# A change to a kernel

A Trainium2 kernel in Tile. Each change is traced through the code before it is run; then its result is given, and at the end why.

## The inputs

From the reference program:

~~~python
D_MODEL = 1024
BATCH = 1
SEQ = 256
DEPTH = 2
N_MIXERS = 4
RMS_EPS = 1e-6
D_FF = ((8 * D_MODEL // 3 + 255) // 256) * 256
DA_HEAD_DIM = 64
DA_HEADS = D_MODEL // (2 * DA_HEAD_DIM)
DA_QBLOCK = 128
RT_HEADS = 4
RT_KEY_DIM = D_MODEL // RT_HEADS
RT_VAL_DIM = 2 * RT_KEY_DIM
RT_CHUNK = 128
SG_WIDTH = 3 * D_MODEL
SG_GROUPS = 8
SG_CHUNK = 128
LRU_WIDTH = ((4 * D_MODEL // 3 + 255) // 256) * 256
LRU_BLOCK = 128
LRU_BLOCKS = LRU_WIDTH // LRU_BLOCK
CONV_WIDTH = 4
RG_C = 8.0
kernel_name = "hybrid_interleaved_macaron_trunk"
~~~

The reference program's inputs, by name, type and shape:

~~~text
x: float32 [1, 256, 1024]
ffn1_norm: float32 [2, 1024]
ffn1_w_in: float32 [2, 1024, 5632]
ffn1_w_out: float32 [2, 2816, 1024]
mix_norm: float32 [2, 1024]
ffn2_norm: float32 [2, 1024]
ffn2_w_in: float32 [2, 1024, 5632]
ffn2_w_out: float32 [2, 2816, 1024]
da_w_in: float32 [1, 1024, 3072]
da_q_gain: float32 [1, 64]
da_k_gain: float32 [1, 64]
da_lambda: float32 [1, 4, 64]
da_subln: float32 [1, 128]
da_w_out: float32 [1, 1024, 1024]
rt_w_in: float32 [1, 1024, 6144]
rt_subln: float32 [1, 4, 512]
rt_w_out: float32 [1, 2048, 1024]
sg_w_in: float32 [0, 1024, 6144]
sg_v_gain: float32 [0, 3072]
sg_w_s: float32 [0, 8, 128, 128]
sg_b_s: float32 [0, 8, 128]
sg_w_out: float32 [0, 3072, 1024]
lr_w_in: float32 [0, 1024, 3072]
lr_conv_w: float32 [0, 4, 1536]
lr_conv_b: float32 [0, 1536]
lr_w_a: float32 [0, 12, 128, 128]
lr_b_a: float32 [0, 1536]
lr_w_x: float32 [0, 12, 128, 128]
lr_b_x: float32 [0, 1536]
lr_lambda: float32 [0, 1536]
lr_w_out: float32 [0, 1536, 1024]
~~~

## The kernel

This version passes the check below.

~~~python
import math
from contextlib import ExitStack
import numpy as np
import concourse.bass as bass
import concourse.tile as tile
from concourse import mybir
from concourse.masks import make_identity
from concourse._compat import with_exitstack
F32 = mybir.dt.float32
F32R = mybir.dt.float32r
BF16 = mybir.dt.bfloat16
AF = mybir.ActivationFunctionType
ALU = mybir.AluOpType
AX = mybir.AxisListType
P = 128
D = 1024
T = 256
NT = T // P
KD = D // P
FF = 2816
EPS = 1e-6
DA_H = 8
DH = 64
RT_H = 4
DV = 512
LAM_INIT = 0.8 - 0.6 * math.exp(0.0)
FAR = 1e30
ROOT_D = 32.0
TAIL = 2
C_DIST = 0
C_DEC = 384
C_END = C_DEC + RT_H * 384
def constants():
    c = np.zeros((P, C_END), np.float32)
    p = np.arange(P)[:, None]
    k = np.arange(T)[None, :]
    for off, n, q0 in ((0, P, 0), (P, T, P)):
        d = (q0 + p) - k[:, :n]
        c[:, C_DIST + off : C_DIST + off + n] = np.where(d >= 0, d, FAR)
    for h in range(RT_H):
        log_g = math.log(1.0 - 2.0 ** (-5.0 - h))
        d = k - p
        dec = np.where(d >= 0, np.exp(np.maximum(d, 0) * log_g), 0.0) / 16.0
        at = C_DEC + h * 384
        c[:, at : at + T] = dec
        c[:, at + T : at + 384] = dec[:, :P]
    return c
class Flow:
    SOON = 300
    def __init__(self):
        self.now, self.tasks, self.n = 0.0, [], 0
        self.urgent, self.idle = 0, lambda: None
        self.free = {"DVE": 0.0, "ACT": 0.0}
    def spawn(self, gen):
        task = {"gen": gen, "due": self.now, "done": False, "n": self.n}
        self.n += 1
        self.tasks.append(task)
        self.step(task)
        return task
    def step(self, task):
        try:
            task["due"] = self.now + next(task["gen"])
        except StopIteration:
            task["done"] = True
            self.tasks.remove(task)
    def tick(self, ns):
        self.now += ns
        while due := [t for t in self.tasks if t["due"] <= self.now]:
            self.step(min(due, key=lambda t: (t["due"], t["n"])))
        if not self.urgent:
            self.idle()
    def wait(self, until):
        while self.now < until:
            self.tick(min(200, until - self.now))
    def join(self, *tasks):
        for task in tasks:
            while not task["done"]:
                self.step(task)
    def charge(self, engine, ns):
        self.free[engine] = max(self.now, self.free[engine]) + ns
    def behind(self, engine, until):
        self.free[engine] = max(self.free[engine], until)
    def soon(self, at, by=0):
        return at <= self.now + self.SOON + by
class Timed:
    def __init__(self, flow, key, engine, fixed, each):
        self.flow, self.key, self.engine, self.fixed, self.each = flow, key, engine, fixed, each
    def __getattr__(self, name):
        issue = getattr(self.engine, name)
        def call(*args, **kw):
            n = max(math.prod(x.shape[1:]) for x in args if hasattr(x, "shape"))
            self.flow.charge(self.key, self.fixed + self.each * n)
            return issue(*args, **kw)
        return call
class Weights:
    RAW, PARTS = 6, 4
    def __init__(self, nc, vec, sca, pool, flow):
        self.nc, self.vec, self.sca, self.pool, self.flow = nc, vec, sca, pool, flow
        self.loads, self.specs = [], []
        self.raws, self.ready, self.parts, self.ends = [], [], [], []
        self.live = self.taken = self.freed = self.lent = 0
        self.landed = 0.0
        self.todo, self.rounded = [], []
        flow.idle = self.paced
    def add(self, src, shape, pieces=1, then=None):
        self.loads.append((src, shape, pieces, then))
        return len(self.loads) - 1
    def part(self, raw, pieces=1, first=None, then=None, frees=None):
        self.specs.append((raw, pieces, first, then, (raw,) if frees is None else frees))
    def cols(self, w, c0, n, k0=0, nk=KD, pieces=1):
        src = w[k0 * P : (k0 + nk) * P, c0 : c0 + n].rearrange("(k p) c -> p k c", p=P)
        self.part(self.add([src], [nk, n], pieces), pieces)
    def pair(self, w, c0, c1, n, k0, nk, pieces=1, then=None):
        src = [
            w[k0 * P : (k0 + nk) * P, c : c + n].rearrange("(k p) c -> p k c", p=P) for c in (c0, c1)
        ]
        return self.add(src, [nk, 2 * n], pieces, then)
    def rows(self, w, k0):
        src = w[k0 * P : (k0 + 2) * P, :].rearrange("(k p) c -> p k c", p=P)
        self.part(self.add([src], [2, w.shape[1]]))
    def seven(self, w, ci, cj, n):
        b22 = self.pair(w, *cj, n, 4, 4)
        b12 = self.pair(w, *cj, n, 0, 4, then=(b22 + 1, b22))
        b11 = self.pair(w, *ci, n, 0, 4)
        b21 = self.pair(w, *ci, n, 4, 4)
        self.part(b11, then=(b11, b12), frees=())
        yield
        self.part(b12, frees=())
        yield
        self.part(b21, frees=())
        yield
        self.part(b11, frees=())
        yield
        self.part(b12, first=(b12, b11, b21, ALU.add), frees=(b12, b21))
        yield
        self.part(b11, first=(b11, b11, b22, ALU.subtract))
        yield
        self.part(b22)
        yield
    def load(self, most=1000):
        while len(self.raws) < min(len(self.loads), most) and self.live < self.RAW - self.lent:
            i = len(self.raws)
            parts, shape, pieces, then = self.loads[i]
            raw = self.pool.tile([P] + shape, F32, tag="raw", name=f"raw{i}", bufs=self.RAW)
            n = shape[0] // pieces
            c = shape[-1] // len(parts)
            for k in range(0, shape[0], n):
                for j, part in enumerate(parts):
                    self.nc.sync.dma_start(
                        raw[:, k : k + n, j * c : (j + 1) * c], part[:, k : k + n, :]
                    )
            self.landed = max(self.landed, self.flow.now + 2000) + 1.5 * math.prod(shape)
            self.raws.append(raw)
            self.ready.append(self.landed)
            self.live += 1
            if then:
                self.dma_sum(*then)
    def dma_sum(self, to, by):
        self.nc.gpsimd.dma_start(self.raws[to], self.raws[by], accum_op=ALU.add)
        self.ready[to] = max(self.ready[to], self.ready[by], self.flow.now) + 9000
    def lend(self, name, dtype, shape):
        self.lent += 1
        return self.pool.tile([P] + shape, dtype, tag="raw", name=name, bufs=self.RAW)
    def give_back(self):
        self.lent -= 1
    def haste(self):
        return 2000 * max(0, 3 - (len(self.parts) - len(self.rounded) - self.taken))
    def can_round(self, forced=False):
        if self.todo:
            return True
        i = len(self.parts)
        if i >= min(len(self.specs), self.freed + self.PARTS):
            return False
        self.load()
        raw, _, first, _, _ = self.specs[i]
        need = [raw] if first is None else [raw, *first[1:3]]
        if max(need) >= len(self.raws):
            return False
        return forced or (
            all(self.flow.soon(self.ready[n]) for n in need)
            and (first is None or self.flow.soon(self.flow.free["DVE"], self.haste()))
        )
    def round(self):
        flow = self.flow
        if not self.todo:
            i = len(self.parts)
            raw, pieces, first, _, _ = self.specs[i]
            if first is not None:
                to, a, b, op = first
                flow.behind("DVE", max(self.ready[a], self.ready[b]))
                self.vec.tensor_tensor(self.raws[to], self.raws[a], self.raws[b], op)
                self.ready[to] = flow.free["DVE"]
            shape = self.loads[raw][1]
            hi = self.pool.tile([P] + shape, F32R, tag="hi", name=f"hi{i}", bufs=self.PARTS)
            lo = self.pool.tile([P] + shape, F32R, tag="lo", name=f"lo{i}", bufs=self.PARTS)
            n = shape[0] // pieces
            self.todo = [(i, slice(k, k + n)) for k in range(0, shape[0], n)]
            self.parts.append((hi, lo))
            self.ends.append(0)
        i, ks = self.todo.pop(0)
        raw = self.specs[i][0]
        flow.behind("ACT", self.ready[raw])
        self.sca.copy(self.parts[i][0][:, ks, :], self.raws[raw][:, ks, :])
        self.rounded.append((i, ks, not self.todo, flow.free["ACT"]))
    def remain(self):
        i, ks, last, end = self.rounded.pop(0)
        hi, lo = self.parts[i]
        raw, _, _, then, frees = self.specs[i]
        self.flow.behind("DVE", end)
        self.vec.tensor_tensor(
            lo[:, ks, :], self.raws[raw][:, ks, :], hi[:, ks, :], ALU.subtract
        )
        if last:
            self.ends[i] = self.flow.free["DVE"]
            if then:
                self.ready[then[0]] = max(self.ready[then[0]], self.ends[i])
                self.dma_sum(*then)
            for raw in frees:
                self.raws[raw] = None
                self.live -= 1
            self.load()
    def paced(self):
        flow = self.flow
        while True:
            by = self.haste()
            if self.rounded and flow.soon(self.rounded[0][3]) and flow.soon(flow.free["DVE"], by):
                self.remain()
            elif len(self.rounded) < 2 and flow.soon(flow.free["ACT"], by) and self.can_round():
                self.round()
            else:
                return
    def take(self):
        i = self.taken
        while len(self.ends) <= i or not self.ends[i]:
            if len(self.parts) > i and not (self.todo and self.todo[0][0] == i):
                self.remain()
            else:
                assert self.can_round(True)
                self.round()
        self.taken += 1
        self.flow.wait(self.ends[i] - 400)
        return self.parts[i]
    def free(self, n=1):
        self.freed += n
def issued(tc):
    return tc.nc.cur_bb.bb.instructions
def keep_order(tc, start, *engines):
    before = {}
    dep = mybir.DependencyInfo(mybir.DependencyClass.NoSync, mybir.DependencyReason.DATA)
    for ins in issued(tc)[start:]:
        if engines and ins.engine not in engines:
            continue
        if ins.engine in before:
            tc.add_manual_dep(ins, before[ins.engine], dep, reason="order")
        before[ins.engine] = ins.name
@with_exitstack
def trunk_kernel(ctx: ExitStack, tc: tile.TileContext, io, out: bass.AP):
    nc = tc.nc
    const = ctx.enter_context(tc.tile_pool(name="const", bufs=1))
    wpool = ctx.enter_context(tc.tile_pool(name="wpool", bufs=4))
    act = ctx.enter_context(tc.tile_pool(name="act", bufs=1))
    blkp = ctx.enter_context(tc.tile_pool(name="blkp", bufs=9))
    work = ctx.enter_context(tc.tile_pool(name="work", bufs=2))
    small = ctx.enter_context(tc.tile_pool(name="small", bufs=4))
    psum = ctx.enter_context(tc.tile_pool(name="psum", bufs=8, space=bass.MemoryType.PSUM))
    flow = Flow()
    vec = Timed(flow, "DVE", nc.vector, 160, 1.04)
    sca = Timed(flow, "ACT", nc.scalar, 190, 0.85)
    wts = Weights(nc, vec, sca, wpool, flow)
    def bank(name):
        return psum.tile([P, 512], F32, tag="ps", name=name)
    def blk(name, dtype, shape):
        return blkp.tile([P] + shape, dtype, tag="blk", name=name)
    h = [act.tile([P, D], F32, tag=f"h{t}", name=f"h{t}") for t in range(NT)]
    def load_x(t):
        for n in range(2):
            ns = slice(n * 512, (n + 1) * 512)
            nc.sync.dma_start(h[t][:, ns], io["x"][0, t * P : (t + 1) * P, ns])
    g_row = blk("g_row", F32, [D])[0:1, :]
    nc.sync.dma_start(g_row, io["ffn1_norm"][0:1, :])
    load_x(0)
    ident = const.tile([P, P], F32, name="ident")
    make_identity(nc, ident)
    half = const.tile([P, 8], F32, name="half")
    vec.memset(half, -0.5)
    ones = const.tile([1, P], F32, name="ones")
    vec.memset(ones, 1.0)
    PAIRS = {"a": (2, 3), "b": (5, 6), "c": (8, 9)}
    ITEMS = (
        "u0 u1 a a o0 a a o1 a u4 a o2 a b b o3 b b o4 b u7 b o5 b c c o6 c c o7 c c u10 c o8"
    ).split()
    def plan_ffn(w_in, w_out):
        first = not wts.specs
        cols = lambda j: (j * 256, FF + j * 256)
        pairs = {p: wts.seven(w_in, cols(i), cols(j), 256) for p, (i, j) in PAIRS.items()}
        for item in ITEMS:
            if item in pairs:
                next(pairs[item])
                continue
            j = int(item[1:])
            if item[0] == "u":
                for i in range(2):
                    pieces = (4, 2)[i] if first and j == 0 else 1
                    wts.part(wts.pair(w_in, *cols(j), 256, 4 * i, 4, pieces), pieces)
            else:
                wts.rows(w_out, 2 * j)
        for c in range(FF // 256 - TAIL, FF // 256):
            wts.rows(w_out, 2 * c)
    def plan_tokens(w, c0):
        for i in range(2):
            wts.cols(w, c0, 512, 4 * i, 4)
    plan_ffn(io["ffn1_w_in"][0], io["ffn1_w_out"][0])
    w = io["da_w_in"][0]
    for c0 in (0, D, 512, D + 512, 2 * D, 2 * D + 512):
        plan_tokens(w, c0)
    for c in range(KD // 2):
        wts.rows(io["da_w_out"][0], 2 * c)
    plan_ffn(io["ffn2_w_in"][0], io["ffn2_w_out"][0])
    plan_ffn(io["ffn1_w_in"][1], io["ffn1_w_out"][1])
    w = io["rt_w_in"][0]
    for hd in range(RT_H):
        plan_tokens(w, 2 * D + hd * DV)
        wts.cols(w, hd * 256, 256)
        wts.cols(w, D + hd * 256, 256)
        plan_tokens(w, 2 * D + RT_H * DV + hd * DV)
    for c in range(RT_H * DV // 256):
        wts.rows(io["rt_w_out"][0], 2 * c)
    plan_ffn(io["ffn2_w_in"][1], io["ffn2_w_out"][1])
    def mm(ps, lhsT, rhs, start, stop, more=False):
        nc.tensor.matmul(ps, lhsT=lhsT, rhs=rhs, start=start, stop=stop, skip_group_check=more)
        flow.tick(7 + rhs.free_size() / 2.4 if lhsT.dtype == F32R else 7 + rhs.free_size() / 0.6)
    xn = [None]
    def mm_tokens(ps, t, part, k0, nk, first, last):
        hi, lo = part
        for k in range(nk):
            xh = xn[0][:, k0 + k, t * P : (t + 1) * P]
            xl = xn[0][:, k0 + k, T + t * P : T + (t + 1) * P]
            mm(ps, xh, hi[:, k, :], first and k == 0, False)
            mm(ps, xl, hi[:, k, :], False, False)
            mm(ps, xh, lo[:, k, :], False, last and k == nk - 1)
    def mm_product(ps, left, part, more=False):
        hi, lo = part
        for k in range(KD // 2):
            lh, ll = left(k)
            mm(ps, lh, hi[:, k, :], k == 0 and not more, False, more)
            mm(ps, ll, hi[:, k, :], False, False, more)
            mm(ps, lh, lo[:, k, :], False, k == KD // 2 - 1, more)
        wts.free()
    def mm_cols(ps, part, c):
        hi, lo = part
        cs = slice(c * P, (c + 1) * P)
        for k in range(KD):
            both = [
                (ps, hi[:, k, cs], xn[0][:, k, :], k == 0, k == KD - 1),
                (ps[:, :T], lo[:, k, cs], xn[0][:, k, :T], False, False),
            ]
            for args in reversed(both) if k == KD - 1 else both:
                mm(*args)
    def transposes(name, src, n):
        pt = bank(name)
        for j in range(n):
            nc.tensor.transpose(pt[:, j * P : (j + 1) * P], src[:, j * P : (j + 1) * P], ident)
        flow.now += 115 * n
        return pt
    def proj_tokens(each, before=(None, None)):
        ws = [wts.take() for _ in range(2)]
        for t in range(NT):
            if before[t] is not None:
                flow.join(before[t])
            ps = bank(f"pj{flow.n}_{t}")
            for i, part in enumerate(ws):
                mm_tokens(ps, t, part, 4 * i, 4, i == 0, i == 1)
                if t == NT - 1:
                    wts.free()
            each(t, ps)
    def split_to(hi, lo, src):
        sca.copy(hi, src)
        flow.behind("DVE", flow.free["ACT"])
        vec.tensor_tensor(lo, src, hi, ALU.subtract)
    def sum_halves(out_ap, ps, name):
        rest = work.tile([P, T], F32, tag="hh", name=f"rest_{name}", bufs=4)
        sca.copy(rest, ps[:, T:])
        flow.behind("DVE", flow.free["ACT"])
        vec.tensor_tensor(out_ap, ps[:, :T], rest, ALU.add)
    def load_gain(src, scale=1.0, n=D, tag="gain"):
        g = work.tile([P, n], F32, tag=tag, name=f"g{flow.n}_{src.tensor.name}", bufs=1)
        nc.sync.dma_start(g, src.partition_broadcast(P))
        if scale != 1.0:
            vec.tensor_scalar_mul(g, g, scale)
        return g
    ssp = {}
    def square_half(t, n, name):
        if n == 0:
            ssp[t] = small.tile([P, 2], F32, tag=f"ssp{t}", name=f"ssp_{name}{t}", bufs=2)
        junk = work.tile([P, 512], BF16, tag="junk", name=f"junk_{name}{t}{n}", bufs=1)
        sca.activation(
            junk,
            h[t][:, n * 512 : (n + 1) * 512],
            AF.Square,
            scale=1.0 / ROOT_D,
            accum_out=ssp[t][:, n : n + 1],
        )
    def inv_rms(ss_ap, n, name):
        r = small.tile([P, n], F32, tag=f"r{n}", name=f"r_{name}")
        nc.gpsimd.tensor_tensor(r, ss_ap, half[:, :n], ALU.pow)
        return r
    def new_xn(name):
        return act.tile([P, KD, 2 * T], F32R, tag="xn", name=f"xn_{name}")
    xs = {}
    def norm_transpose(t, dst, gain, name, sums=None):
        v = small.tile([P, 1], F32, tag="ssv", name=f"v_{name}{t}")
        vec.tensor_scalar(v, ssp[t][:, 0:1], ssp[t][:, 1:2], EPS, ALU.add, ALU.add)
        r = inv_rms(v, 1, f"{name}{t}")
        x = xs[t] = blk(f"xs_{name}{t}", F32, [2, 512])
        for n in range(2):
            sl = slice(n * 512, (n + 1) * 512)
            vec.scalar_tensor_tensor(x[:, n, :], h[t][:, sl], r, gain[n], ALU.mult, ALU.mult)
        yield 3200
        for n in range(2):
            pt = transposes(f"pt_{name}{t}{n}", x[:, n, :], 4)
            split_to(
                dst[:, n * 4 : n * 4 + 4, t * P : (t + 1) * P],
                dst[:, n * 4 : n * 4 + 4, T + t * P : T + (t + 1) * P],
                pt.rearrange("p (k c) -> p k c", c=P),
            )
            if n == 0:
                yield 600
        if t == NT - 1:
            flow.urgent -= 1
            if sums is not None:
                sums.append(flow.spawn(sums_transpose(sums, name)))
    def sums_transpose(sums, name):
        x0, x1 = xs[0], xs[1]
        yield 500
        ab = blk(f"ab_{name}", F32, [2, 512])
        cd = blk(f"cd_{name}", F32, [2, 512])
        vec.tensor_tensor(ab[:, 0, :], x1[:, 1, :], x1[:, 0, :], ALU.subtract)
        vec.scalar_tensor_tensor(
            ab[:, 1, :], ab[:, 0, :], -1.0, x0[:, 0, :], ALU.mult, ALU.subtract
        )
        vec.tensor_tensor(cd[:, 0, :], x0[:, 0, :], x1[:, 0, :], ALU.subtract)
        vec.scalar_tensor_tensor(
            cd[:, 1, :], x0[:, 1, :], -1.0, ab[:, 1, :], ALU.mult, ALU.subtract
        )
        for i, src in ((2, cd), (1, ab), (0, ab), (3, cd)):
            yield max(1000, flow.free["DVE"] - flow.now + 500)
            pt = transposes(f"ps_{name}{i}", src[:, i % 2, :], 4)
            s = blk(f"sum_{name}{i}", F32R, [2, 4, P])
            split_to(s[:, 0], s[:, 1], pt.rearrange("p (k c) -> p k c", c=P))
            sums[i] = s
    class OutProj:
        def __init__(self, nk, src, coef, name, gain, last=False, sums=None):
            self.nk, self.src, self.coef, self.name = nk, src, coef, name
            self.gain, self.last, self.sums = gain, last, sums
            self.ys = None
        def mms(self, t, c0, n, c, part):
            hi, lo = part
            y = self.ys[t, c0 // 512][:, c0 % 512 : c0 % 512 + n]
            for k in range(2):
                kk = 2 * c + k
                ah, al = self.src(kk)
                ah, al = ah[:, t * P : (t + 1) * P], al[:, t * P : (t + 1) * P]
                cs = slice(c0, c0 + n)
                more = self.last and (t, c0 // 512) == (NT - 1, 1)
                mm(y, ah, hi[:, k, cs], kk == 0, False, more)
                mm(y, al, hi[:, k, cs], False, False, more)
                mm(y, ah, lo[:, k, cs], False, kk == self.nk - 1, more)
        def chunk(self, c):
            if self.ys is None:
                self.ys = {
                    (t, i): bank(f"y_{self.name}{t}{i}") for t in range(NT) for i in range(2)
                }
            part = wts.take()
            for t in range(NT):
                for i in range(2):
                    self.mms(t, i * 512, 512, c, part)
            wts.free()
        def finish(self):
            name, last = self.name, self.last
            pieces = [[(0, 512), (512, 512)] for _ in range(NT)]
            if last:
                pieces[-1][1:] = [(512, 256), (768, 256)]
            tails = [wts.take() for _ in range(TAIL)]
            tasks = []
            if not last:
                xn[0] = new_xn(name)
            for t in range(NT):
                for c0, n in pieces[t]:
                    if not last and (t, c0) == (0, 512):
                        flow.urgent += 1
                    for i, part in enumerate(tails):
                        self.mms(t, c0, n, self.nk // 2 - TAIL + i, part)
                        if t == NT - 1 and c0 + n == D:
                            wts.free()
                    cs = slice(c0, c0 + n)
                    y = self.ys[t, c0 // 512][:, c0 % 512 : c0 % 512 + n]
                    vec.scalar_tensor_tensor(
                        h[t][:, cs], y, self.coef, h[t][:, cs], ALU.mult, ALU.add
                    )
                    if last:
                        nc.sync.dma_start(out[0, t * P : (t + 1) * P, cs], h[t][:, cs])
                    else:
                        square_half(t, c0 // 512, name)
                if not last:
                    halves = [self.gain[:, :512], self.gain[:, 512:]]
                    tasks.append(
                        flow.spawn(norm_transpose(t, xn[0], halves, name, self.sums))
                    )
            return tasks
    def out_proj(nk, src, coef, name, gain, sums=None):
        y = OutProj(nk, src, coef, name, gain, sums=sums)
        for c in range(nk // 2 - TAIL):
            y.chunk(c)
        return y.finish()
    def new_sums():
        return [None] * 4
    def ffn(name, before, sums, next_gain, next_sums=None, last=False):
        hT, done, ends = {}, {}, {}
        def gate(tag, src, sign=1.0):
            s = work.tile([P, 256], F32, tag="s", name=f"s_{tag}")
            sca.activation(s, src[:, :256], AF.Silu, scale=sign)
            flow.behind("DVE", flow.free["ACT"])
            g = work.tile([P, 256], F32, tag="hh", name=f"g_{tag}", bufs=4)
            if sign == 1.0:
                vec.tensor_tensor(g, src[:, 256:], s, ALU.mult)
            else:
                vec.scalar_tensor_tensor(g, src[:, 256:], sign, s, ALU.mult, ALU.mult)
            return g, flow.free["DVE"]
        def finish_unit(j, gs):
            yield max(g[1] for g in gs) - flow.now + 500
            pt = bank(f"ptg_{name}{j}")
            for i in range(2):
                for t in range(NT):
                    at = (2 * i + t) * P
                    nc.tensor.transpose(
                        pt[:, at : at + P], gs[t][0][:, i * P : (i + 1) * P], ident
                    )
            flow.now += 300
            hT[j] = blk(f"hT_{name}{j}", F32R, [2, 2, T])
            split_to(hT[j][:, :, 0, :], hT[j][:, :, 1, :], pt.rearrange("p (i c) -> p i c", c=T))
            ends[j] = flow.free["DVE"]
        def unit(j):
            ws, gs = [], []
            for t in range(NT):
                if j == 0:
                    flow.join(before[t])
                if t == 0:
                    ws = [wts.take() for _ in range(2)]
                ps = bank(f"ps_{name}{j}{t}")
                for i, part in enumerate(ws):
                    mm_tokens(ps, t, part, 4 * i, 4, i == 0, i == 1)
                    if t == NT - 1:
                        wts.free()
                gs.append(gate(f"{name}{j}{t}", ps))
                if name == "f0" and j == t == 0:
                    keep_order(tc, opening)
            done[j] = flow.spawn(finish_unit(j, gs))
        def units(i, j):
            yield
            flow.join(sums[-1])
            tag = f"{name}{i}"
            def x(t, k0):
                ts, tl = slice(t * P, (t + 1) * P), slice(T + t * P, T + (t + 1) * P)
                return lambda k: (xn[0][:, k0 + k, ts], xn[0][:, k0 + k, tl])
            def s(n):
                return lambda k: (sums[n][:, 0, k, :], sums[n][:, 1, k, :])
            def out_of(what, ps):
                to = work.tile([P, 512], F32, tag="xs", name=f"{what}_{tag}", bufs=3)
                sca.copy(to, ps)
                return to, flow.free["ACT"]
            b1 = bank(f"b1_{tag}")
            mm_product(b1, x(0, 0), wts.take())
            p1, copied = out_of("p1", b1)
            yield
            b3 = bank(f"b3_{tag}")
            mm_product(b3, s(2), wts.take())
            p7, seven = out_of("p7", b3)
            yield
            b2 = bank(f"b2_{tag}")
            mm_product(b2, x(0, 4), wts.take())
            flow.behind("DVE", copied)
            vec.tensor_tensor(p1, b2, p1, ALU.add)
            g11 = gate(f"{tag}_11", p1)
            yield
            flow.wait(copied)
            mm_product(b1, s(1), wts.take(), True)
            u2, copied = out_of("u2", b1)
            yield
            flow.wait(seven)
            mm_product(b3, x(1, 4), wts.take(), True)
            flow.behind("DVE", copied)
            vec.tensor_tensor(u2, b3, u2, ALU.add)
            g21 = gate(f"{tag}_21", u2)
            done[i] = flow.spawn(finish_unit(i, (g11, g21)))
            yield
            flow.wait(copied)
            mm_product(b1, s(0), wts.take(), True)
            vec.scalar_tensor_tensor(p7, b1, -1.0, p7, ALU.mult, ALU.subtract)
            summed = flow.free["DVE"]
            g22 = gate(f"{tag}_22", p7)
            yield
            flow.wait(summed)
            mm_product(b1, s(3), wts.take(), True)
            g12 = gate(f"{tag}_12", b1, -1.0)
            done[j] = flow.spawn(finish_unit(j, (g12, g22)))
            yield
        def src(k):
            flow.join(done[k // 2])
            flow.wait(ends[k // 2])
            return hT[k // 2][:, k % 2, 0, :], hT[k // 2][:, k % 2, 1, :]
        y = OutProj(FF // P, src, 0.5, f"{name}o", next_gain, last, next_sums)
        pairs = {p: units(*ij) for p, ij in PAIRS.items()}
        for p in pairs.values():
            next(p)
        for item in ITEMS:
            if item in pairs:
                next(pairs[item])
            else:
                {"u": unit, "o": y.chunk}[item[0]](int(item[1:]))
        return y.finish()
    def attention(before, next_gain, next_sums):
        dist = const.tile([P, 384], F32, name="dist")
        nc.sync.dma_start(dist, io["consts"][:, C_DIST : C_DIST + 384])
        gq = const.tile([P, 1], F32, name="gq")
        gk = const.tile([P, 1], F32, name="gk")
        go = const.tile([P, 1], F32, name="go")
        for m in range(2):
            ms = slice(m * DH, (m + 1) * DH)
            nc.sync.dma_start(gq[ms, :], io["da_q_gain"].rearrange("a d -> d a"))
            nc.sync.dma_start(gk[ms, :], io["da_k_gain"].rearrange("a d -> d a"))
        nc.sync.dma_start(go, io["da_subln"].rearrange("a d -> d a"))
        vec.tensor_scalar_mul(gk, gk, math.sqrt(DH))
        vec.tensor_scalar_mul(go, go, math.sqrt(2 * DH) * (1.0 - LAM_INIT))
        lam = work.tile([P, 4, DH], F32, tag="a", name="lam")
        nc.sync.dma_start(lam, io["da_lambda"][0].partition_broadcast(P))
        lp = const.tile([P, 2, DH], F32, name="lp")
        vec.tensor_tensor(lp, lam[:, 0::2, :], lam[:, 1::2, :], ALU.mult)
        ls = const.tile([P, 2], F32, name="ls")
        vec.tensor_reduce(ls, lp, AX.X, ALU.add)
        le = const.tile([P, 2], F32, name="le")
        sca.activation(le, ls, AF.Exp)
        nlam = const.tile([P, 1], F32, name="nlam")
        vec.tensor_scalar(nlam, le[:, 1:2], le[:, 0:1], LAM_INIT, ALU.subtract, ALU.subtract)
        def grouped_norm(ps, ng, dim, name, w0, w1):
            sq = work.tile([P, 512], F32, tag="xs", name=f"sq_{name}", bufs=3)
            sca.activation(sq, ps, AF.Square)
            ss = small.tile([P, ng], F32, tag=f"ss{ng}", name=f"ss_{name}")
            vec.tensor_reduce(ss, sq.rearrange("p (g d) -> p g d", d=dim), AX.X, ALU.add)
            vec.tensor_scalar_add(ss, ss, dim * EPS)
            r = inv_rms(ss, ng, name)
            yield w0
            qn = work.tile([P, 512], F32, tag="xs", name=f"qn_{name}", bufs=3)
            vec.tensor_tensor(
                qn.rearrange("p (g d) -> p g d", d=dim),
                ps.rearrange("p (g d) -> p g d", d=dim),
                r.unsqueeze(2).broadcast_to([P, ng, dim]),
                ALU.mult,
            )
            yield w1
            return transposes(f"ptn_{name}", qn, 4).rearrange("p (j c) -> p j c", c=P)
        def heads_norm(t, ps, dst, gcol, name):
            pt = yield from grouped_norm(ps, 8, DH, name, 4000, 7000)
            sca.activation(dst[:, :, t * P : (t + 1) * P], pt, AF.Identity, scale=gcol)
        def proj_heads(gcol, name, before=(None, None)):
            dst = blk(f"T_{name}", F32, [4, T])
            tasks = []
            proj_tokens(
                lambda t, ps: tasks.append(
                    flow.spawn(heads_norm(t, ps, dst, gcol, f"{name}{t}"))
                ),
                before,
            )
            return dst, tasks
        sides = (slice(0, P), slice(P, 384))
        def head(g, hh, qT, kT, need, wait, res):
            yield wait
            flow.join(*need)
            slope = 2.0 ** (-8.0 * (g * 4 + hh + 1) / DA_H)
            z = small.tile([P, 4], F32, tag="z", name=f"z_{g}{hh}")
            ps_ = []
            for m in range(2):
                name = f"{g}{hh}{m}"
                ms = slice(m * DH, (m + 1) * DH)
                ps = bank(f"s_{name}")
                nc.tensor.matmul(
                    ps[:, 0:P], lhsT=qT[ms, hh, 0:P], rhs=kT[ms, hh, 0:P], start=True, stop=True
                )
                nc.tensor.matmul(
                    ps[:, P:384], lhsT=qT[ms, hh, P:T], rhs=kT[ms, hh, :], start=True, stop=True
                )
                flow.now += 650
                sb = work.tile([P, 384], F32, tag="a", name=f"sb_{name}")
                vec.scalar_tensor_tensor(sb, dist, -slope, ps[:, :384], ALU.mult, ALU.add)
                nm = small.tile([P, 2], F32, tag="nm", name=f"nm_{name}")
                p = work.tile([P, 384], F32, tag="sb"[m], name=f"p_{name}")
                for t, cs in enumerate(sides):
                    vec.tensor_reduce(nm[:, t : t + 1], sb[:, cs], AX.X, ALU.max, negate=True)
                    sca.activation(
                        p[:, cs],
                        sb[:, cs],
                        AF.Exp,
                        bias=nm[:, t : t + 1],
                        accum_out=z[:, 2 * m + t : 2 * m + t + 1],
                    )
                ps_.append(p)
            yield (2500, 5000)[g]
            rz = small.tile([P, 4], F32, tag="rz", name=f"rz_{g}{hh}")
            vec.reciprocal(rz, z)
            vec.tensor_scalar(rz[:, 2:4], rz[:, 2:4], nlam, None, ALU.mult)
            a = work.tile([P, 384], F32, tag="att", name=f"att_{g}{hh}")
            for t, cs in enumerate(sides):
                vec.tensor_scalar(
                    ps_[1][:, cs], ps_[1][:, cs], rz[:, 2 + t : 3 + t], None, ALU.mult
                )
                vec.scalar_tensor_tensor(
                    a[:, cs], ps_[0][:, cs], rz[:, t : t + 1], ps_[1][:, cs], ALU.mult, ALU.add
                )
            yield (6500, 5500)[g]
            pt = transposes(f"pa_{g}{hh}", a, 3)
            if hh % 2 == 0:
                res[g, hh // 2] = blk(f"aT_{g}{hh}", F32, [2, 384])
            sca.copy(res[g, hh // 2][:, hh % 2, :], pt[:, :384])
        aTs, oT = {}, {}
        def values(g, v, need, outs):
            po = [bank(f"po_{g}{t}") for t in range(NT)]
            for hh in range(4):
                flow.join(need[hh])
                if hh == 0:
                    yield (800, 5000)[g]
                aT = aTs[g, hh // 2][:, hh % 2, :]
                hs = slice(hh * P, (hh + 1) * P)
                for t, cs, vt, first, last in (
                    (0, slice(0, P), 0, True, True),
                    (1, slice(P, T), 0, True, False),
                    (1, slice(T, 384), 1, False, True),
                ):
                    nc.tensor.matmul(
                        po[t][:, hs], lhsT=aT[:, cs], rhs=v[:, vt, hs], start=first, stop=last
                    )
                flow.now += 670
                yield 0
            norms = [flow.spawn(values_norm(g, t, po[t], outs)) for t in range(NT)]
            yield 0
            flow.join(*norms)
        def values_norm(g, t, po, outs):
            wait = (2500, (3500, 4500)[t])[g]
            pt = yield from grouped_norm(po, 4, 2 * DH, f"o{g}{t}", 3500, wait)
            hi = outs[:, :, 0, t * P : (t + 1) * P]
            lo = outs[:, :, 1, t * P : (t + 1) * P]
            sca.activation(hi, pt, AF.Identity, scale=go)
            flow.behind("DVE", flow.free["ACT"])
            vec.scalar_tensor_tensor(lo, pt, go, hi, ALU.mult, ALU.subtract)
        heads = {}
        for g in range(2):
            qT, tq = proj_heads(gq, f"q{g}", before if g == 0 else (None, None))
            kT, tk = proj_heads(gk, f"k{g}")
            waits = [(11000, 12000)[g] + 4000 * hh for hh in range(4)]
            heads[g] = [
                flow.spawn(head(g, hh, qT, kT, tq + tk, wait, aTs)) for hh, wait in enumerate(waits)
            ]
        tv = []
        for g in range(2):
            v = blk(f"v_{g}", F32, [NT, 512])
            proj_tokens(lambda t, ps, v=v: sca.copy(v[:, t, :], ps))
            oT[g] = wts.lend(f"oT_{g}", F32R, [4, 2, T])
            tv.append(flow.spawn(values(g, v, heads[g], oT[g])))
        def src(k):
            flow.join(tv[k // 4])
            if k == 4 and wts.lent == 2:
                wts.give_back()
            return oT[k // 4][:, k % 4, 0, :], oT[k // 4][:, k % 4, 1, :]
        ready = out_proj(KD, src, 1.0, "dao", next_gain, next_sums)
        wts.give_back()
        return ready
    def retention(before, next_gain, next_sums):
        mT, done = [], []
        def mix(hd, v, qk, sg, sub, dec, pair):
            yield 4000
            sT = bank(f"sT_{hd}")
            for cs, ks, qs in (
                (slice(0, T), slice(0, P), slice(0, T)),
                (slice(T, 384), slice(P, T), slice(P, T)),
            ):
                for dk in range(2):
                    nc.tensor.matmul(
                        sT[:, cs],
                        lhsT=qk[:, 2 + dk, ks],
                        rhs=qk[:, dk, qs],
                        start=dk == 0,
                        stop=dk == 1,
                    )
            flow.now += 1300
            pT = work.tile([P, 384], F32, tag="att", name=f"pT_{hd}")
            vec.tensor_tensor(pT, sT[:, :384], dec, ALU.mult)
            ph = work.tile([P, 384], F32R, tag="s", name=f"ph_{hd}")
            pl = work.tile([P, 384], F32R, tag="b", name=f"pl_{hd}")
            split_to(ph, pl, pT)
            yield 3500
            po = [bank(f"rpo_{hd}{t}") for t in range(NT)]
            for t, cs, vt, first, last in (
                (0, slice(0, P), 0, True, True),
                (1, slice(P, T), 0, True, False),
                (1, slice(T, 384), 1, False, True),
            ):
                for lhs, rhs in ((ph, 0), (ph, 1), (pl, 0)):
                    nc.tensor.matmul(
                        po[t],
                        lhsT=lhs[:, cs],
                        rhs=v[rhs][:, vt, :],
                        start=first and lhs is ph and rhs == 0,
                        stop=last and lhs is pl,
                    )
            flow.now += 2000
            rs = []
            for t in range(NT):
                junk = work.tile([P, 512], BF16, tag="junk", name=f"rj_{hd}{t}", bufs=1)
                ss = small.tile([P, 1], F32, tag="ssr", name=f"ssr_{hd}{t}")
                sca.activation(junk, po[t], AF.Square, accum_out=ss)
                vec.tensor_scalar_add(ss, ss, DV * EPS)
                rs.append(inv_rms(ss, 1, f"rt{hd}{t}"))
            yield from gated(hd, po, rs, sg, pair)
        def gated(hd, po, rs, sg, pair):
            while len(gates[hd]) < NT:
                yield 1000
            ms = []
            for t in range(NT):
                m = work.tile([P, 512], F32, tag="xs", name=f"m_{hd}{t}", bufs=3)
                vec.scalar_tensor_tensor(m, po[t], rs[t], sg[:, t, :], ALU.mult, ALU.mult)
                ms.append(m)
            yield 4500
            for t in range(NT):
                pt = transposes(f"ptm_{hd}{t}", ms[t], 4).rearrange("p (j c) -> p j c", c=P)
                split_to(
                    pair[:, :, 0, t * P : (t + 1) * P], pair[:, :, 1, t * P : (t + 1) * P], pt
                )
                yield 0
        gates = {}
        for hd in range(RT_H):
            dec = work.tile([P, 384], F32, tag="dec", name=f"dec_{hd}", bufs=1)
            nc.sync.dma_start(dec, io["consts"][:, C_DEC + hd * 384 : C_DEC + (hd + 1) * 384])
            sub = load_gain(io["rt_subln"][0, hd], math.sqrt(DV), DV, "sub")
            v = [blk(f"rv_{hd}{i}", F32R, [NT, DV]) for i in range(2)]
            proj_tokens(
                lambda t, ps: split_to(v[0][:, t, :], v[1][:, t, :], ps),
                before if hd == 0 else (None, None),
            )
            qk = blk(f"rqk_{hd}", F32, [4, T])
            for i in range(2):
                part = wts.take()
                for c in range(2):
                    ps = bank(f"pqk_{hd}{i}{c}")
                    mm_cols(ps, part, c)
                    if c == 1:
                        wts.free()
                    sum_halves(qk[:, 2 * i + c, :], ps, f"qk{hd}{i}{c}")
            sg = blk(f"sg_{hd}", F32, [NT, DV])
            pair = wts.lend(f"mT_{hd}", F32R, [4, 2, T])
            mT.append(pair)
            gates[hd] = []
            done.append(flow.spawn(mix(hd, v, qk, sg, sub, dec, pair)))
            def gate(t, ps):
                sca.activation(sg[:, t, :], ps, AF.Silu)
                vec.tensor_tensor(sg[:, t, :], sg[:, t, :], sub, ALU.mult)
                gates[hd].append(t)
            proj_tokens(gate)
        def src(k):
            flow.join(done[k // 4])
            if RT_H - wts.lent < k // 4:
                wts.give_back()
            return mT[k // 4][:, k % 4, 0, :], mT[k // 4][:, k % 4, 1, :]
        ready = out_proj(RT_H * DV // P, src, 1.0, "rto", next_gain, next_sums)
        wts.give_back()
        return ready
    wts.load(1)
    load_x(1)
    wts.load()
    warm = bank("warm")
    for _ in range(3):
        nc.tensor.transpose(warm[:, :P], ident, ident)
    g0 = [bank(f"g0{n}") for n in range(2)]
    for n in range(2):
        nc.tensor.matmul(
            g0[n], lhsT=ones, rhs=g_row[:, n * 512 : (n + 1) * 512], start=True, stop=True
        )
    for _ in range(3):
        nc.tensor.transpose(warm[:, :P], ident, ident)
    xn[0] = new_xn("in")
    flow.urgent += 1
    ready = []
    opening = len(issued(tc))
    for n in range(2):
        square_half(0, n, "in")
    sums = new_sums()
    ready.append(flow.spawn(norm_transpose(0, xn[0], g0, "in")))
    for _ in range(4):
        wts.round()
    for _ in range(2):
        wts.remain()
    flow.join(ready[0])
    for _ in range(2):
        wts.remain()
    for n in range(2):
        square_half(1, n, "in")
    for _ in range(4):
        wts.round()
    wts.remain()
    ready.append(flow.spawn(norm_transpose(1, xn[0], g0, "in", sums)))
    for _ in range(3):
        wts.remain()
    ready = ffn("f0", ready, sums, load_gain(io["mix_norm"][0]))
    sums = new_sums()
    ready = attention(ready, load_gain(io["ffn2_norm"][0]), sums)
    then = new_sums()
    ready = ffn("f1", ready, sums, load_gain(io["ffn1_norm"][1]), then)
    ready = ffn("f2", ready, then, load_gain(io["mix_norm"][1]))
    sums = new_sums()
    ready = retention(ready, load_gain(io["ffn2_norm"][1]), sums)
    ffn("f3", ready, sums, None, last=True)
    keep_order(tc, 0, mybir.EngineType.SP)
    assert wts.freed == len(wts.specs) and not flow.tasks
_INS = [
    "x", "ffn1_norm", "ffn1_w_in", "ffn1_w_out", "mix_norm", "ffn2_norm", "ffn2_w_in", "ffn2_w_out",
    "da_w_in", "da_q_gain", "da_k_gain", "da_lambda", "da_subln", "da_w_out",
    "rt_w_in", "rt_subln", "rt_w_out",
]
def kernel(**inputs):
    import concourse.bacc as _bacc
    from concourse.bass_utils import run_bass_kernel_spmd as _run
    nc = _bacc.Bacc("TRN2", target_bir_lowering=False, num_devices=1)
    arrays, io = {}, {}
    given = {n: np.ascontiguousarray(inputs[n]) for n in _INS} | {"consts": constants()}
    for name, a in given.items():
        arrays[f"in_{name}_dram"] = a
        io[name] = nc.dram_tensor(
            f"in_{name}_dram", a.shape, mybir.dt.from_np(a.dtype), kind="ExternalInput"
        ).ap()
    out = nc.dram_tensor("out_0_dram", (1, T, D), F32, kind="ExternalOutput").ap()
    with tile.TileContext(nc) as tc:
        trunk_kernel(tc, io, out)
    r = _run(nc, [arrays], core_ids=[0])
    return r.results[0]["out_0_dram"]
~~~

## The check

Each version is built for the chip and then run in the instruction-level simulator with its race detector on. The run must end, and the outputs must be finite and agree with the reference within bounds. A version can fail by a data race, a semaphore race, a deadlock, NaN or inf, wrong values, a read of memory that it has not written, or a refusal by the build. The simulator fills memory that was never written with NaN and refuses most reads of bytes that still belong to an earlier tile. Tile gives a tile its slot at its first write; tiles of one tag take their slots in the order in which the code first writes them, while other ready work may be reordered; a deadlock over slots is found when the kernel is built.

## Change 1, to the kernel above

~~~diff
--- before.py
+++ after.py
@@ -916,7 +916,7 @@
     sums = new_sums()
     ready = retention(ready, load_gain(io["ffn2_norm"][1]), sums)
     ffn("f3", ready, sums, None, last=True)
-    keep_order(tc, 0, mybir.EngineType.SP)
+    keep_order(tc, 0, mybir.EngineType.SP, mybir.EngineType.Activation)
     assert wts.freed == len(wts.specs) and not flow.tasks
 _INS = [
     "x", "ffn1_norm", "ffn1_w_in", "ffn1_w_out", "mix_norm", "ffn2_norm", "ffn2_w_in", "ffn2_w_out",
~~~

### Trace

1. The diff has one hunk. The final `keep_order(tc, 0, mybir.EngineType.SP)` gains `mybir.EngineType.Activation`. No tile, shape, index, pool tag or PSUM bank changes. Every ScalarE instruction from index 0 gets a NoSync edge to the ScalarE instruction traced before it.

2. What the call does. `for ins in issued(tc)[start:]` skips engines not in `engines`. It then runs `tc.add_manual_dep(ins, before[ins.engine], dep, reason="order")` and sets `before[ins.engine] = ins.name`. The first ScalarE instruction gets no edge; the second points at the first, and the last `sca.copy` of `f3` points at its predecessor. All edges point backwards in trace order, as the data edges do, so together they form no cycle. No data wait is removed, and no operand is new.

3. Duplicate edges. `unit(0)` of `f0` already calls `keep_order(tc, opening)` with no engines named, which chains ScalarE from `square_half(0, 0, "in")` to the first `gate`. Those pairs now receive the same edge twice. `add_manual_dep` is not printed, so no finding rests on this.

4. The suspicion is slots. Does a ScalarE first write need a slot that only a later-traced instruction frees? With SP and ScalarE both chained, such a case could close a cycle. Steps 5 to 8 count live tiles in trace order.

5. `hi`/`lo`, 4 slots. `can_round` refuses `i >= self.freed + self.PARTS`, so hi4 follows the `wts.free()` of part 0. That call comes after the matmuls in `unit`, `mm_product` and `chunk`. In `finish`, the free fires at `t == NT - 1 and c0 + n == D`, after that part's last `mms`. `raw` has 6 slots, bounded by `self.live < self.RAW - self.lent`. `lend` does not test `live`: `oT_0` can be created with 6 raws live. Its first write comes later, in `values_norm`, after parts have been consumed and `load` has stopped refilling. That is likely enough but depends on the pacing model.

6. `xs`, 3 slots, in `units`. p1 is last read by gate 11 in item 3. p7 is read by gate 22 in item 6. u2 is the third tile and is read in item 5. The next pair's p1 comes after item 7, so at most 3 are live. In `grouped_norm`, sq is read at once by `tensor_reduce`. qn lives 7000 ns until `transposes`. One `mm_tokens` is 12 matmuls of 220 ns, so a token tile takes 5280 ns. With q0 t0 spawned at time 0: qn0 lives 4000–11000, sq1 comes at 5280, qn1 lives 9280–16280, and the next sq comes at 10560. That makes three live, which fits exactly. A stall in `take` only widens the gaps.

7. Attention work tags, 2 slots each. Heads start 4000 ns apart. `p` for m=0 uses tag "s" and is read 2500 ns (g=0) or 5000 ns (g=1) later, so two are live at most. `att` is written by VectorE and held 6500 or 5500 ns, again two. The tags `z`, `nm` and `rz` have 4 slots. `xn` has 1 slot: ScalarE's `split_to` in `norm_transpose` writes it when all matmuls on the old `xn` are already traced. `junk` has no reader.

8. PSUM, 8 banks, and `blk`, 9 slots. During an FFN, `ys` holds 4 banks, and b1, b3, b2 or ptg bring the count to 7 or 8. b2 is read straight after its product. In retention, `po` holds 2 banks until `gated`, beside pj. For `blk` in an FFN, the 4 sums stay live until pair c reads them. Around `u10`, hT8, hT9 and hT10 come, while xs, ab and cd are already read. At the FFN boundary the count is hT9, hT10, xs0, xs1, ab, cd and sums arriving after the hT tiles are read, under 9. In attention, 4 q/k tiles, v_0, v_1 and the aT tiles reach about 9 while group 0's q/k tiles die at head (0,3). This count is tight, and exact interleaving depends on modelled time.

9. The accumulator. `accum_out` activations in `square_half`, `head` and `mix` write their own columns, and a fixed trace order interleaves nothing new between them. Exp, Silu and Square switching changes only table loads, which the Trainium skill, ScalarE: Activation LUTs, says the back end places before each activation that needs one.

10. Forecast. The change only adds backward ordering edges, so races, unwritten reads and wrong values gain no new source. The one live risk is a slot deadlock at build. The riskiest access is ScalarE's first write into a lent `raw` tile or an attention `blk` tile. The guards `self.live < self.RAW - self.lent` and `self.freed + self.PARTS` keep the trace order feasible for the weight tags, and no count above exceeds its pool. A pass is expected, with deadlock as the residual risk.

Verdict before the run: it passes the check (chance of passing: 77 in 100).

### Result

The version deadlocked.

~~~text
DeadlockException: Deadlock detected!
Tile oT_0_2160 (needed by I-2243, InstActivation from kernel.py::93) is waiting for a slot of tag 'raw' of pool 'wpool' (bufs=6); all of that tag's slots are held by raw46_1764, raw47_1821, raw48_1910, raw49_2081, raw50_2117, raw51_2147.
Tile sb_130_2327 (needed by I-2328, InstTensorScalarPtr from kernel.py::93) is waiting for a slot of tag 'a' of pool 'work' (bufs=2); all of that tag's slots are held by sb_120_2278, sb_121_2289.
If the tiles on a line above must be live at the same time, raise bufs= for their tag or give some of them another tag.
  line 938, in kernel: with tile.TileContext(nc) as tc:
~~~

## Trying a fix

The first line says that the activation I-2243, likely the hi write in values_norm, needs a slot for oT_0 while raw46 to raw51 hold all 6. lend raises lent but leaves live at 6; load then only stops refilling. Nothing makes the code trace a round and remain of raw46 before that write. The copy of raw46 is likely traced later on ScalarE, and the Activation argument of the final keep_order chains it behind I-2243: a cycle. The wait of sb_130 for sb_120 and sb_121 likely follows, since their Exp activations stand behind I-2243 too. A repair must drain one raw tile in the trace before each loan. Doing it in lend also covers oT_1 and mT_0 to mT_3, and keeps both chains.

~~~diff
--- before.py
+++ after.py
@@ -161,4 +161,10 @@
     def lend(self, name, dtype, shape):
         self.lent += 1
+        while self.live > self.RAW - self.lent:
+            if self.rounded:
+                self.remain()
+            else:
+                assert self.can_round(True)
+                self.round()
         return self.pool.tile([P] + shape, dtype, tag="raw", name=name, bufs=self.RAW)
     def give_back(self):
~~~

After lend, live plus lent is at most RAW, so trace order alone supplies the slot. Every lend follows a wts.free() with no tick between, so at least one part fits under freed + PARTS, and each part near a loan frees one raw tile; the assert should hold. The drained part comes earlier in the modelled time. Remaining risk: another tag, such as blk or xs, whose order under the ScalarE chain the first deadlock hid. Chance of passing: 77 in 100.

The patched version passed the check.

The run confirms that draining `raw` in `lend` closes the deadlock with both chains kept; the patched version was not run on a chip. It cures the fault, at the price of placing some `round` and `remain` work earlier in the trace. The cause's "A repair must drain one raw tile" is too strict: enough `bufs` for the tag with `RAW` left at 6, or a tag of its own with enough slots for the lent tiles, would also supply a slot if SBUF has the room; neither was run. Raising `RAW` itself raises the limit in `load` as well, so `live` can fill the new slots before the loan. The loans of `oT_1` and `mT_0` to `mT_3` were not tested alone.

## Why change 1 failed

The rule comes from Tile: a tile takes its slot at its first write. Once an engine is held to trace order, the release of a slot that its write needs must not depend on an instruction that this engine traces after that write. Here the release of raw46 needs the ScalarE copy and then the VectorE subtract, which waits for that copy. Before the change ScalarE was not chained there and could run the pending copy first, which protected the overbooking in `lend`. No program is built.

On a chip. The build stops while the instructions are being ordered, so no program exists and nothing reaches a chip.

The trace in hindsight. Step 5 found the hole, "`oT_0` can be created with 6 raws live", then dropped it as "likely enough". That holds if `paced` releases a raw before the first write in `values_norm`. `values` yields 800 and then only 0, and the printed `join` calls `step` and never `tick`, so `flow.join(*norms)` skips the waits of `values_norm`. Numbering the parts would have shown that raw46 is part 55, which `can_round` admits only at `freed` = 52, just before the `lend`.

Step 10 was false: "no count above exceeds its pool". There were 7 `raw` tiles for 6 slots, and `self.live < self.RAW - self.lent` stops only later loads.

Step 6 skipped a factor: 12 matmuls of 220 ns are 2640 ns, and two `mm_tokens` per tile give 5280. Step 7 never counted tag "a". The patched version shows no second fault in the check.

To carry over. When a change pins an engine to trace order in a Tile kernel, take each tile that this engine writes first into a possibly full tag, and check that a slot can be released without any instruction that the same engine traces after that write. That instruction may be the engine's own read of the old tile, or one on which another engine's read of it waits. A guard that limits only later allocations, or a yield that `join` skips, does not establish this.
